# A change to a kernel

A Trainium2 kernel in raw Bass. Each change is traced through the code before it is run; then its result is given, and at the end why.

## The inputs

From the reference program:

~~~python
D_MODEL = 1024
BATCH = 1
SEQ = 2048
DEPTH = 1
DEC_BATCH = 8
DEC_SEQ = 4
PAST_LEN = 4096
PAGE_SIZE = 128
HEAD_DIM = 64
D_ATT = D_MODEL // 2
N_HEADS = D_ATT // HEAD_DIM
N_KV_HEADS = 2
IDX_HEADS = 4
IDX_DIM = 64
TOPK_MAX = 256
Q_BLOCK = 128
N_BUCKETS = 32
MAX_DISTANCE = 128
D_SSD = D_MODEL - D_ATT
SSD_HEAD_DIM = 64
SSD_HEADS = D_SSD // SSD_HEAD_DIM
SSD_GROUPS = 2
D_STATE = 64
CONV_W = 4
CONV_DIM = D_SSD + 2 * SSD_GROUPS * D_STATE
SSD_CHUNK = 128
N_EXPERT_GROUPS = 4
EXPERTS_PER_GROUP = 8
N_EXPERTS = N_EXPERT_GROUPS * EXPERTS_PER_GROUP
TOP_K_INNER = 2
D_EXPERT = D_MODEL // 2
ROW_BLOCK = 128
EPS = 1e-6
SPLIT_SIZES = (D_ATT, N_KV_HEADS * HEAD_DIM, N_KV_HEADS * HEAD_DIM, IDX_HEADS * IDX_DIM, IDX_DIM, IDX_HEADS, D_SSD, CONV_DIM, SSD_HEADS)
IN_DIM = D_ATT + 4 * N_KV_HEADS * HEAD_DIM // 2 + IDX_HEADS * IDX_DIM + IDX_DIM + IDX_HEADS + D_SSD + CONV_DIM + SSD_HEADS
kernel_name = 'hymba_dsa_ssd_hier_moe_step'
~~~

The reference program's inputs, by name, type and shape:

~~~text
x_prompt: float32 [1, 2048, 1024]
x_sample: float32 [8, 4, 1024]
cache_k: float32 [1, 320, 128, 2, 64]
cache_v: float32 [1, 320, 128, 2, 64]
cache_kidx: float32 [1, 320, 128, 64]
state_conv: float32 [1, 8, 3, 768]
state_ssm: float32 [1, 8, 8, 64, 64]
page_table: int32 [8, 32]
rel_bias: float32 [32, 8]
norm1_w: float32 [1, 1024]
w_in: float32 [1, 1024, 2380]
conv_w: float32 [1, 4, 768]
conv_b: float32 [1, 768]
dt_bias: float32 [1, 8]
a_log: float32 [1, 8]
d_skip: float32 [1, 8]
ssd_norm_w: float32 [1, 512]
w_out: float32 [1, 1024, 1024]
norm2_w: float32 [1, 1024]
w_router_group: float32 [1, 1024, 4]
b_router_group: float32 [1, 4]
w_router_expert: float32 [1, 1024, 32]
b_router_expert: float32 [1, 32]
w_gate: float32 [1, 32, 1024, 512]
w_up: float32 [1, 32, 1024, 512]
w_down: float32 [1, 32, 512, 1024]
norm_f_w: float32 [1024]
~~~

## The kernel

This version passes the check below. Parts that the changes do not touch are left out, as marked.

~~~python
from contextlib import ExitStack
import numpy as np
import concourse.bass as bass
from concourse import mybir
F32 = mybir.dt.float32
I32 = mybir.dt.int32
U32 = mybir.dt.uint32
BF16 = mybir.dt.bfloat16
ALU = mybir.AluOpType
ACT = mybir.ActivationFunctionType
AX = mybir.AxisListType
ds = bass.ds
P = 128
D = 1024
KD = D // P
SEQ = 2048
DEC_B, DEC_T = 8, 4
DEC = DEC_B * DEC_T
TOK = SEQ + DEC
TILES = SEQ // P
PAST = 4096
PAGE = 128
NPAGE = PAST // PAGE
KEYS_DEC = PAST + DEC_T
HD = 64
HEADS, KVH, IDXH = 8, 2, 4
TOPK = 256
SSD_H, SSD_G, STATE = 8, 2, 64
CONV_DIM = 768
CT = CONV_DIM // P
XBC0, Z0, DT0 = 1604, 1092, 2372
IN_DIM = 2380
WV0, WI0, WD0, WQI0, WKI0, WZ0, WX0 = 640, 768, 772, 780, 1036, 1100, 1612
NEXP = 32
NGRP = 4
DE = 512
EPS = 1e-6
NEG = -1.0e30
LOW = -1.0e37
LEAD = 64
BR = 32
SHIFT = BR.bit_length() - 1
UPE = LEAD // BR
UNITS = NEXP * UPE
LEAST = 2
UNSURE = (UNITS + LEAST * NEXP) * BR
MAXS = LEAST * NEXP + 2 * -(-(TOK - LEAD - LEAST * BR) // BR)
GROUP = 4
GW = GROUP * P
NG = TILES // GROUP
# ... lines 51 to 56 stand in the diff
MASKN = GW * (NG - 1)
MASKW = sum(GW * (NG - 2) + P * (s + 1) for s in range(GROUP))
def rel_bucket(dist):
    n = np.maximum(dist, 0)
    part = (np.log(np.maximum(n, 1).astype(np.float32) / np.float32(16)) / np.float32(np.log(8.0)) * np.float32(16))
    return np.where(n < 16, n, np.minimum(16 + part.astype(np.int32), 31))
def constants():
    c = {}
    r = np.arange(P)
    c["ident"] = np.eye(P)
    c["upto"] = r[:, None] <= r[None, :]
    c["before"] = r[:, None] < r[None, :]
    c["neg_after"] = np.where(r[:, None] <= r[None, :], 0.0, NEG)
    d = np.arange(DEC)
    same = d[:, None] // DEC_T == d[None, :] // DEC_T
    pad = np.zeros((P, 4 * DEC))
    pad[:DEC, 0:DEC] = same & (d[:, None] <= d[None, :])
    pad[:DEC, DEC:2 * DEC] = same
    pad[:DEC, 2 * DEC:3 * DEC] = np.where(same & (d[:, None] <= d[None, :]), 0.0, NEG)
    pad[:DEC, 3 * DEC:3 * DEC + DEC_B] = d[:, None] // DEC_T == np.arange(DEC_B)[None, :]
    c["dec"] = pad
    c["qpos"] = r[:, None] + P * np.arange(TILES)[None, :]
    rel = np.zeros((P, 384))
    dist = 255 - np.arange(383)
    rel[rel_bucket(dist), np.arange(383)] = 1.0
    rel[BUCKETS:] = 0
    c["bucket_prompt"] = rel
    near = np.zeros((P, NEAR))
    mt = np.zeros((P, DEC_T))
    for t in range(DEC_T):
        key = KEYS_DEC - NEAR + np.arange(NEAR)
        near[t * BUCKETS + rel_bucket(PAST + t - key), np.arange(NEAR)] = 1.0
        mt[t * BUCKETS:(t + 1) * BUCKETS, t] = 1.0
    c["bucket_dec"] = near
    c["t_of_row"] = mt
    c["t_mod"] = r[:, None] % DEC_T == np.arange(DEC_T)[None, :]
    c["dec_adm"] = np.where(np.arange(DEC_T)[None, :] > r[:, None], LOW, 0.0)
    c["dec_adm_t"] = np.where(r[:, None] > np.arange(DEC_T)[None, :], LOW, 0.0)
    c["same_row"] = r[:, None] % DEC == r[None, :] % DEC
    c["seg_before"] = c["same_row"] & (r[:, None] // DEC < r[None, :] // DEC)
    c["p_mod"] = np.stack([r, r % 32, r // 32, r // 64], 1)
    c["iota_e"] = np.broadcast_to(np.arange(NEXP), (P, NEXP))
    c["grp_of_e"] = np.broadcast_to(np.arange(NEXP) // 8, (P, NEXP))
    c["bit_f"] = np.broadcast_to(np.append(2.0 ** np.arange(BITS - 1, -1, -1), 0), (P, BITS + 1))
    tok = r[:, None] + P * np.arange(TILES + 1)[None, :]
    c["tok"] = tok
    cols, at = {}, 0
    arrays = []
    for k, v in c.items():
        v = np.asarray(v, np.float32)
        cols[k] = (at, at + v.shape[1])
        at += v.shape[1]
        arrays.append(v)
    return np.ascontiguousarray(np.concatenate(arrays, 1)), cols
CONST, CCOL = constants()
ROWK = 8
PER = P * ROWK // PAGE
MG = NPAGE // PER
PSEG = PAST // MG
SEG = PSEG + DEC_T
def picks():
    r, c = np.arange(P), np.arange(P)
    p = {}
    shift = np.zeros((P, P + DEC - DEC_T))
    for m in range(MG):
        for h in range(IDXH):
            for t in range(DEC_T):
                shift[32 * m + DEC_T * h + t, DEC - DEC_T + 32 * m + t] = 1.0
    p["shift"] = shift
    p["page"] = r[:, None] // (PAGE // ROWK) == np.arange(PER)[None, :]
    p["row"] = r[:, None] % (PAGE // ROWK)
    p["adm"] = np.where(r[:, None] < 3 * DEC, -3.0e38, np.where(np.arange(DEC_T)[None, :] > r[:, None] % DEC_T, LOW, 0.0))
    p["row_of"] = (r[:, None] // 32 == c[None, :] // 32) & (r[:, None] % DEC_T == c[None, :] % DEC_T)
    p["seq"] = r[:, None] % 32 // DEC_T == np.arange(DEC_B)[None, :]
    cols, at = {}, 0
    for k, v in p.items():
        cols[k] = (at, at + v.shape[1])
        at += v.shape[1]
    return np.ascontiguousarray(np.concatenate([np.asarray(v, np.float32) for v in p.values()], 1)), cols
PICK, PK = picks()
# ... lines 137 to 140 left out
class Alloc:
# ... lines 142 to 154 left out
    def sem(self, name):
        sem = self.nc.alloc_semaphore(name=f"{self.stage}_{name}")
        self.sems.append(sem)
        return sem
# ... lines 159 to 162 left out
def load_gate_up(sp, io, buf, e, sem):
    for n, name in enumerate(("w_gate", "w_up")):
        sp.dma_start(buf[:, :, n, :], io[name][0, e].rearrange("(k p) f -> p k f", p=P)).then_inc(sem, 16)
def load_down(sp, io, buf, e, sem):
    sp.dma_start(buf[:], io["w_down"][0, e].rearrange("(k p) f -> p k f", p=P)).then_inc(sem, 16)
# ... lines 168 to 174 left out
def project(nc, io, keep):
    with Alloc(nc, "pj") as a:
# ... lines 177 to 192 left out
        half = a.sb("half", [P, GROUP])
# ... lines 194 to 332 left out
        def _(pool):
            pool.memset(half[:], -0.5)
            pool.memset(halo[:], 0.0).then_inc(powd, 1)
            pool.wait_ge(powd, 1)
            def normalise(g, parts, subs):
                pool.wait_ge(mean, g + 1)
                pool.tensor_tensor(rstd[0:parts, :], ms[0:parts, :], half[0:parts, :], ALU.pow).then_inc(powd, 1)
# ... lines 340 to 370 left out
        def _(v):
# ... lines 372 to 415 left out
            def index_scores(h, s):
                row = row_of(h, s)
                for kc in range(h + 1):
                    wd = width(h, s, kc)
                    dst = row[:, GW * kc:GW * kc + wd]
                    v.drain()
                    if kc == h:
                        if s:
                            v.memset(dst[:, 0:P * s], 0.0)
                        v.tensor_scalar(dst[:, P * s:wd], keep["before"], LOW, None, ALU.mult)
                    for hd in range(IDXH):
# ... lines 427 to 429 left out
                        if kc < h and hd == 0:
                            v.tensor_scalar(dst, rl[:, hd, 0:wd], weight, None, ALU.mult).then_inc(sc_ok, 1)
                        else:
                            v.scalar_tensor_tensor(dst, rl[:, hd, 0:wd], weight, dst, ALU.mult, ALU.add).then_inc(sc_ok, 1)
# ... lines 434 to 569 left out
        def _(act_e):
# ... lines 571 to 601 left out
            def silu(g, m):
                act_e.wait_ge(conved_p if m % 2 else conved_v, CT // 2 * g + m // 2 + 1)
                buf = act[:, m % 2, :]
                act_e.activation(buf, buf, ACT.Silu).then_inc(silud, 1)
# ... lines 606 to 668 left out
        def _(pe):
# ... lines 670 to 696 left out
            def index_products(h, s, kc):
                wd = width(h, s, kc)
                b = blocks_before(h, s, kc)
                for h0 in (0, 2):
                    if b:
                        pe.wait_ge(relu_ok, IDXH * (b - 1) + h0 + 2)
                    for hd in (h0, h0 + 1):
                        hs = slice(HD * (hd % 2), HD * (hd % 2) + HD)
                        bank = (rw if hd < 2 else zp)[hd % 2]
                        pe.matmul(bank[:, 0:wd], qis[hs, hd // 2, P * s:P * s + P], keep["kiT"][hs, GW * kc:GW * kc + wd],
# ... lines 707 to 784 left out
def ssd_prompt(nc, io, keep):
    with Alloc(nc, "sp") as a:
# ... lines 787 to 789 left out
        after = a.sb("after", [P, P])
        ident_b, mask_b = a.sb("ident_b", [P, P], BF16), a.sb("mask_b", [P, P], BF16)
        half = a.sb("half", [P, 2])
# ... lines 793 to 834 left out
        def _(sp):
# ... lines 836 to 850 left out
            for c in range(NC):
                if 2 <= c < 2 + DEC_B:
                    b = c - 2
                    for half in range(2):
                        sp.dma_start(keep["raw"][:, b, half, :].rearrange("q (g n) -> q g n", g=2),
                                     io["state_ssm"][0, b].rearrange("(g c h) p n -> c (h p) g n", g=2, c=2)[half]).then_inc(keep["raw_in"], 16)
# ... lines 857 to 874 left out
        def _(pool):
            pool.memset(half[:], -0.5)
            pool.wait_ge(prep_v, 4)
            def power(c):
                pool.wait_ge(ms_ok, c + 1)
                pool.tensor_tensor(rstd[:], ms[:], half[:], ALU.pow).then_inc(pow_ok, 1)
# ... lines 881 to 900 left out
        def _(s):
# ... lines 902 to 918 left out
            def decays(c, half):
                s.wait_ge(seg_ok, c + 2)
                s.wait_ge(yd_ok, max(c, 1) if isinstance(c, int) else c)
                for n in range(2):
                    s.activation(dec[:, half, 4 * n:4 * n + 4, :], seg[n][:].rearrange("p (h i) -> p h i", i=P), ACT.Exp).then_inc(dec_ok, 1)
# ... lines 924 to 1130 left out
def ssd_sample(nc, io, keep):
    with Alloc(nc, "sd") as a:
# ... lines 1133 to 1180 left out
        def _(pool):
# ... lines 1182 to 1186 left out
            pool.tensor_tensor(rstd[:], ms[:], keep["half"][0:R, 0:2], ALU.pow).then_inc(pow_ok, 1)
# ... lines 1188 to 1343 left out
def score_sample(nc, io, keep):
    with Alloc(nc, "ss") as a:
# ... lines 1346 to 1413 left out
        def _(v):
# ... lines 1415 to 1422 left out
            for half in range(2):
                for h in range(IDXH):
                    hs = slice(HD * (h % 2), HD * (h % 2) + HD)
                    v.tensor_copy(qib[HD * half:HD * half + HD, :, T * h:T * h + T], keep["qiTd"][hs, h // 2, :].rearrange("p (b t) -> p b t", t=T))
# ... lines 1427 to 1587 left out
def attend_prompt(nc, io, keep):
    with Alloc(nc, "ap") as a:
# ... lines 1590 to 1655 left out
        def use_half(n, half):
            j, c = order[n]
            return piece0[j] + len(pieces(TILE[j])) * c + 2 * n + half
        def before(use):
            for n in range(FIRST):
                for half in range(2):
                    if use_half(n, half) == use:
                        return relu_ok, IDXH * n + 2 * half + 2
# ... lines 1664 to 1824 left out
                    v.tensor_scalar(dst[:, P * s:w], keep["before"], LOW, None, ALU.mult)
# ... lines 1826 to 1985 left out
        def _(pe):
# ... lines 1987 to 1990 left out
            def index_half(n, half):
                s, kc, w = index_block(n)
                use = use_half(n, half)
                if kc == 0 and half == 0:
                    pe.wait_ge(qi_in[s], 16)
                free(use)
                for h in (2 * half, 2 * half + 1):
# ... lines 1998 to 2326 left out
def mix_out(nc, io, keep):
    with Alloc(nc, "mo") as a:
# ... lines 2329 to 2398 left out
        def _(sp):
# ... lines 2400 to 2427 left out
            for t in range(NT):
# ... lines 2429 to 2444 left out
                if t == 3:
                    load_gate_up(sp, io, keep["ew_gu"], 0, keep["ew_gu_in"])
                if t == 6:
                    load_down(sp, io, keep["ew_d"], 0, keep["ew_d_in"])
        @block.gpsimd
        def _(pool):
            with pool.Fori(0, TILES) as t:
                pool.wait_ge(sm["ms_ok"], t + 1)
                pool.tensor_tensor(rstd[:], ms[:], keep["half"][:, 0:1], ALU.pow).then_inc(sm["pow_ok"], 1)
            pool.wait_ge(sm["ms_ok"], NT)
            pool.tensor_tensor(rstd[0:DEC, :], ms[0:DEC, :], keep["half"][0:DEC, 0:1], ALU.pow).then_inc(sm["pow_ok"], 1)
# ... lines 2456 to 2640 left out
            pe.wait_ge(keep["wo_in"], 16 * (KD + 4))
            pe.wait_ge(sm["xn_ok"], 1)
            pe.sem_inc(sm["near_ok"], 2)
            def unit_map(u, par):
                q = slice(0, rows_of(u))
                pe.wait_ge(sm["one_ok"], u + 2)
                pe.sem_inc(sm["go"], 1)
                for k in range(2):
                    mm = pe.matmul(pm[0:BR, 0:UNITS], oneof[q, par, k, :], oneunit[q, par, k].rearrange("p e u -> p (e u)"),
                                   start=isinstance(u, int) and u == 0 and k == 0, stop=isinstance(u, int) and u == TILES and k == 1)
                mm.then_inc(sm["near_ok"], 1)
            def logits(u):
                q = slice(0, rows_of(u))
                pe.wait_ge(sm["xt_ok"], u + 1)
                pe.sem_inc(sm["go"], 1)
                for k in range(KD):
                    mm = pe.matmul(pl[q, 0:LG], xnT[:, k, q], wr[:, k, :], start=(k == 0), stop=(k == KD - 1))
                mm.then_inc(sm["l_ok"], 1)
            def step(t, par, project, route, late):
                if isinstance(t, int) and t == 1:
                    pe.wait_ge(sm["w_in"], 16 * 4)
                if project:
                    rows = rows_of(t)
                    r = slice(0, rows)
                    if rows == DEC:
                        pe.wait_ge(sm["cd_in"], 16)
                        for k in range(4):
                            mm = pe.transpose(tp[:, k * P:k * P + DEC], catd[:, k * P:(k + 1) * P], ident[r, r])
                        mm.then_inc(sm["cd_t"], 1)
                        pe.wait_ge(sm["cd_ok"], 1)
                    else:
                        pe.wait_ge(c_in[par], 8 * (t - par) + 16)
                    if not (isinstance(t, int) and t < 2):
                        pe.wait_ge(sm["h_ok"], t - 1)
                    for n in range(2):
                        if n and route:
                            logits(t - 2)
                        for k in range(KD):
                            if n == 0 and k == 4:
                                pe.wait_ge(sm["ct_ok"], t + 1)
                                pe.sem_inc(sm["go"], 1)
                            att = catT[:, par, k - 4, r] if k >= 4 else catdT[:, k, :] if rows == DEC else catA[:, par, k, :]
                            mm = pe.matmul(po[par][n][r, :], att, wo[:, k, 512 * n:512 * n + 512], start=(k == 0), stop=(k == KD - 1))
                    mm.then_inc(sm["o_ok"], 1)
                elif route:
                    logits(t - 2)
                if route:
                    q = slice(0, rows_of(t - 2))
                    pe.wait_ge(sm["a_ok"], t - 1)
                    pe.sem_inc(sm["go"], 1)
                    pe.matmul(pr[q, 0:NEXP], keep["before"][q, q], A[q, :], start=True, stop=False)
                    pe.matmul(pr[q, 0:NEXP], ones[:, q], Asum[:], start=False, stop=True).then_inc(sm["r_ok"], 1)
                if late:
                    unit_map(t - 3, 1 - par)
            over_steps(pe, step)
            pe.wait_ge(sm["r_cp"], NT)
            pe.matmul(pr[:, 64:64 + NEXP], ones[:], Asum[:], start=True, stop=True).then_inc(sm["tot_ok"], 1)
            unit_map(TILES, TILES % 2)
            for i in range(2 * NT):
                r = slice(0, rows_of(i // 2))
                pe.wait_ge(sm["oh_ok"], i + 1)
                mm = pe.matmul(pl[0:BR, 0:MAXS], onerow[r, i // 2, i % 2, :], oneblk[r, i, :], start=(i == 0), stop=(i == 2 * NT - 1))
            mm.then_inc(sm["map_ok"], 1)
def h_ring(keep, n):
    return (keep["kT"], keep["kiT"])[n // 2][:, D * (n % 2):D * (n % 2) + D]
def final_norm(keep):
    return keep["V"][:].rearrange("p t d -> p (t d)")[:, 0:D]
def experts(nc, io, keep):
    with Alloc(nc, "ex") as a:
        wgu = [keep["ew_gu"], a.sb("wgu", [P, KD, 2, DE]), keep["wo"][:].rearrange("p k (n f) -> p k n f", n=2)]
        wd = [keep["ew_d"], a.sb("wd", [P, DE // P, D])]
        rows = keep["rows"]
        cur = [a.sb(f"cur{n}", [P, 1], I32) for n in range(2)]
        xgF, xg1, xgS = a.sb("xgF", [P, UPE, D // 4]), a.sb("xg1", [P, D // 4]), a.sb("xgS", [P, D // 4])
        xTF, xTS = a.sb("xTF", [P, KD, UPE, BR]), a.sb("xTS", [P, KD, BR])
        sgF, hidF = a.sb("sgF", [P, DE // 2]), a.sb("hidF", [P, DE // 2])
        sgS, hidS = a.sb("sgS", [P, DE // 4]), a.sb("hidS", [P, DE // 4])
        hTF, hTS = a.sb("hTF", [P, 2, 2, LEAD]), a.sb("hTS", [P, 4, BR])
        yF, yS = a.sb("yF", [P, D // 2]), a.sb("yS", [P, D // 4])
        pguF, phF, pyF, pguS, phS, pyS = (a.ps(n) for n in ("pguF", "phF", "pyF", "pguS", "phS", "pyS"))
        names = ("xgF_in", "xF_ok", "began", "guF_ok", "sgF_ok", "hidF_ok", "hF_t", "hF_ok", "yF_ok", "yF_cp", "yF_st",
                 "xgS_in", "xS_ok", "guS_ok", "sgS_ok", "hidS_ok", "hS_t", "hS_ok", "yS_ok", "yS_cp", "yS_st", "go")
        sm = {n: a.sem(n) for n in names}
        gu_in = [keep["ew_gu_in"], a.sem("gu_in1"), a.sem("gu_in2")]
# ... lines 2725 to 2730 stand in the diff
            hi = eng.value_load(keep["blocks"][0:1, e + 1:e + 2], min_val=LEAST * (e + 1), max_val=MAXS - LEAST * (NEXP - e - 1))
            return eng.Fori(lo + 1, hi)
# ... lines 2733 to 2745 stand in the diff
            for e in range(2, NEXP):
                if e + 1 < NEXP:
                    gate_up(e + 1)
                down(e)
            for t in range(4):
                sp.dma_start(h_ring(keep, t)[:], io["h"][t * P:t * P + P, :]).then_inc(keep["h_in"][t], 16)
            sp.dma_start(final_norm(keep), io["norm_f_w"].unsqueeze(0).to_broadcast([P, D])).then_inc(keep["nf_in"], 16)
        @block.gpsimd
        def _(pool):
            def gather_first(e):
                for u in range(UPE):
                    pool.indirect_dma_start(xgF[:, u, :], None, quarters, bass.IndirectOffsetOnAxis(ap=rows[:, UPE * e + u:UPE * e + u + 1], axis=0)).then_inc(sm["xgF_in"], 16)
            gather_first(0)
            for e in range(NEXP):
                lo = first_small(pool, e)
                if e:
                    pool.wait_ge(sm["xF_ok"], e + 1)
                pool.tensor_copy(cur[0][:], rows[:, ds(lo + UNITS, 1)])
                pool.drain()
                pool.indirect_dma_start(xg1[:], None, quarters, bass.IndirectOffsetOnAxis(ap=cur[0][:, 0:1], axis=0)).then_inc(sm["xgS_in"], 16)
                if e + 1 < NEXP:
                    if e == 0:
                        pool.wait_ge(sm["xF_ok"], 1)
                    gather_first(e + 1)
                with more_small(pool, e, lo) as b:
                    pool.wait_ge(sm["xS_ok"], b)
                    pool.tensor_copy(cur[1][:], rows[:, ds(b + UNITS, 1)])
                    pool.drain()
                    pool.indirect_dma_start(xgS[:], None, quarters, bass.IndirectOffsetOnAxis(ap=cur[1][:, 0:1], axis=0)).then_inc(sm["xgS_in"], 16)
        @block.scalar
        def _(s):
            s.sem_inc(sm["yS_st"], 16)
            s.sem_inc(sm["yS_cp"], 1)
            def gate_small(b):
                s.wait_ge(sm["guS_ok"], 4 * b + 4)
                s.activation(sgS[:], pguS[:, 0:DE // 4], ACT.Silu).then_inc(sm["sgS_ok"], 1)
            def turned_small(b):
                s.wait_ge(sm["hS_t"], b + 1)
                s.activation(hTS[:], phS[:, 0:P].rearrange("p (k t) -> p k t", k=4), ACT.Copy).then_inc(sm["hS_ok"], 1)
            def copy_small(before):
                s.wait_ge(sm["yS_ok"], 4 * before)
                s.wait_ge(sm["yS_st"], 16 * before)
                s.activation(yS[:], pyS[:, 0:D // 4], ACT.Copy).then_inc(sm["yS_cp"], 1)
            def store_small(before):
                row = s.snap(before * BR + (UNITS - 1) * BR)
                s.wait_ge(sm["yS_cp"], before + 1)
                s.dma_start(io["yslot"][ds(row, BR), :].rearrange("r (q c) -> q r c", q=4), yS[:]).then_inc(sm["yS_st"], 16)
            for e in range(NEXP):
                lo = first_small(s, e)
                s.wait_ge(sm["guF_ok"], 2 * e + 2)
                s.activation(sgF[:], pguF[:, 0:DE // 2], ACT.Silu).then_inc(sm["sgF_ok"], 1)
                if e:
                    copy_small(lo)
                s.wait_ge(sm["hF_t"], e + 1)
                s.activation(hTF[:], phF[:, 0:2 * P].rearrange("p (k h t) -> p k h t", k=2, h=2), ACT.Copy).then_inc(sm["hF_ok"], 1)
                if e:
                    store_small(lo)
                gate_small(lo)
                s.wait_ge(sm["yF_ok"], 2 * e + 2)
                if e:
                    s.wait_ge(sm["yF_st"], 16 * e)
                s.activation(yF[:], pyF[:], ACT.Copy).then_inc(sm["yF_cp"], 1)
                turned_small(lo)
                s.wait_ge(sm["yF_cp"], e + 1)
                s.dma_start(io["yslot"][LEAD * e:LEAD * e + LEAD, :].rearrange("r (t c) -> t r c", t=2), yF[:]).then_inc(sm["yF_st"], 16)
                with more_small(s, e, lo) as b:
                    gate_small(b)
                    copy_small(b)
                    turned_small(b)
                    store_small(b)
            n = first_small(s, NEXP)
            copy_small(n)
            store_small(n)
            s.wait_ge(sm["yF_st"], 16 * NEXP)
            s.wait_ge(sm["yS_st"], n * 16 + 16)
            s.sem_inc(sm["go"], 1)
        @block.vector
        def _(v):
            def turn_first(e):
                v.wait_ge(sm["xgF_in"], 16 * UPE * (e + 1))
                v.transpose(xTF[:].rearrange("p k h t -> p h k t"), xgF[:].rearrange("p h (k t) -> p h k t", t=32)).then_inc(sm["xF_ok"], 1)
            def hidden_small(b):
                v.wait_ge(sm["sgS_ok"], b + 1)
                v.tensor_tensor(hidS[:], sgS[:], pguS[:, DE // 4:DE // 2], ALU.mult).then_inc(sm["hidS_ok"], 1)
            turn_first(0)
            for e in range(NEXP):
                lo = first_small(v, e)
                v.wait_ge(sm["xgS_in"], 16 * lo + 16)
                v.transpose(xTS[:], xg1[:].rearrange("p (k t) -> p k t", t=32)).then_inc(sm["xS_ok"], 1)
                v.wait_ge(sm["sgF_ok"], e + 1)
                v.tensor_tensor(hidF[:], sgF[:], pguF[:, DE // 2:DE], ALU.mult).then_inc(sm["hidF_ok"], 1)
                if e + 1 < NEXP:
                    turn_first(e + 1)
                hidden_small(lo)
                with more_small(v, e, lo) as b:
                    v.wait_ge(sm["xgS_in"], 16 * b + 16)
                    v.transpose(xTS[:], xgS[:].rearrange("p (k t) -> p k t", t=32)).then_inc(sm["xS_ok"], 1)
                    hidden_small(b)
        @block.tensor
# ... lines 2845 to 2851 stand in the diff
                        mm = pe.matmul(pguF[LEAD * t:LEAD * t + LEAD, :], xTF[:, k, :, :], wgu[e % 3][:, k, :, 256 * t:256 * t + 256], start=(k == 0), stop=(k == KD - 1))
                        if k == KD - 1:
                            mm.then_inc(sm["guF_ok"], 1)
                        elif k == 0 and t == 0:
                            mm.then_inc(sm["began"], 1)
            def turn(e):
                pe.wait_ge(sm["hidF_ok"], e + 1)
                for k in range(2):
# ... lines 2860 to 2866 stand in the diff
                for k in range(4):
                    for t in range(2):
                        mm = pe.matmul(pyF[LEAD * t:LEAD * t + LEAD, :], hTF[:, k % 2, k // 2, :], wd[e % 2][:, k, 512 * t:512 * t + 512], start=(k == 0), stop=(k == 3))
                        if k == 3:
                            mm.then_inc(sm["yF_ok"], 1)
            def gate_up_small(e):
                for k in range(KD):
                    for q in range(4):
                        mm = pe.matmul(pguS[BR * q:BR * q + BR, 0:DE // 2], xTS[:, k, :], wgu[e % 3][:, k, :, P * q:P * q + P], start=(k == 0), stop=(k == KD - 1))
                        if k == KD - 1:
                            mm.then_inc(sm["guS_ok"], 1)
            def turn_small(b):
                pe.wait_ge(sm["hidS_ok"], b + 1)
                pe.transpose(phS[:, 0:P], hidS[:], ident).then_inc(sm["hS_t"], 1)
            def down_small(before, e):
                pe.wait_ge(sm["hS_ok"], before)
                pe.wait_ge(sm["yS_cp"], before)
                for k in range(4):
                    for q in range(4):
                        mm = pe.matmul(pyS[BR * q:BR * q + BR, 0:D // 4], hTS[:, k, :], wd[e % 2][:, k, 256 * q:256 * q + 256], start=(k == 0), stop=(k == 3))
                        if k == 3:
                            mm.then_inc(sm["yS_ok"], 1)
            for e in range(NEXP):
                lo = first_small(pe, e)
                gate_up(e)
                if e:
                    down_small(lo, e - 1)
                turn(e)
                pe.wait_ge(sm["xS_ok"], lo + 1)
                gate_up_small(e)
                down(e)
                turn_small(lo)
                with more_small(pe, e, lo) as b:
                    pe.wait_ge(sm["xS_ok"], b + 1)
                    gate_up_small(e)
                    down_small(b, e)
                    turn_small(b)
            n = first_small(pe, NEXP)
            down_small(n, NEXP - 1)
def combine(nc, io, keep):
    with Alloc(nc, "co") as a:
        NT, NB = TILES + 1, 4
        ya, yb, o = (a.sb(n, [P, NB, D]) for n in ("ya", "yb", "o"))
        junk = a.sb("junk", [P, D])
        nf = final_norm(keep)
        ssq, ms, rstd = (a.sb(n, [P, NB]) for n in ("ssq", "ms", "rstd"))
        mixed, sq_ok, ms_ok, pow_ok, o_ok = (a.sem(n) for n in ("mixed", "sq_ok", "ms_ok", "pow_ok", "o_ok"))
        h_in = keep["h_in"]
        y_in, st = ([a.sem(f"{n}{i}") for i in range(NB)] for n in ("y_in", "st"))
        block = a.block()
        def rows_of(t):
            return P if t < TILES else DEC
        @block.sync
        def _(sp):
            def load(t):
                rows = rows_of(t)
                sp.dma_start(h_ring(keep, t % NB)[0:rows, :], io["h"][t * P:t * P + rows, :]).then_inc(h_in[t % NB], 16)
            for t in range(NB, NT):
                sp.wait_ge(o_ok, t - NB + 1)
                load(t)
        @block.gpsimd
        def _(pool):
            def gather(t):
                rows = rows_of(t)
                for k, dst in enumerate((ya, yb)):
                    pool.indirect_dma_start(dst[0:rows, t % NB, :], None, io["yslot"],
                                            bass.IndirectOffsetOnAxis(ap=keep["slot"][0:rows, 2 * t + k:2 * t + k + 1], axis=0)).then_inc(y_in[t % NB], 16)
            for t in range(NB):
                gather(t)
            for t in range(NT):
                r, n = slice(0, rows_of(t)), t % NB
                pool.wait_ge(ms_ok, t + 1)
                if t >= NB:
                    pool.wait_ge(o_ok, t - NB + 1)
                pool.tensor_tensor(rstd[r, n:n + 1], ms[r, n:n + 1], keep["half"][r, 0:1], ALU.pow).then_inc(pow_ok, 1)
                if t + NB < NT:
                    gather(t + NB)
        @block.scalar
        def _(s):
            def store(t):
# ... lines 2947 to 2997 left out
INPUTS = ["x_prompt", "x_sample", "cache_k", "cache_v", "cache_kidx", "state_conv", "state_ssm", "page_table", "rel_bias",
          "norm1_w", "w_in", "conv_w", "conv_b", "dt_bias", "a_log", "d_skip", "ssd_norm_w", "w_out", "norm2_w",
          "w_router_group", "b_router_group", "w_router_expert", "b_router_expert", "w_gate", "w_up", "w_down", "norm_f_w"]
# ... lines 3001 to 3010 left out
def trunk_step(nc, io, stages=99):
# ... lines 3012 to 3014 left out
    with Alloc(nc, "keep") as a:
        keep = {
# ... lines 3017 to 3022 left out
            "half": a.sb("half", [P, 32]),
# ... lines 3024 to 3037 left out
        with Alloc(nc, "ini") as b:
# ... lines 3039 to 3044 left out
            def _(v):
                v.memset(keep["dtr"][:], 0.0)
                v.memset(keep["half"][:], -0.5)
# ... lines 3048 to 3066 left out
        with Alloc(nc, "out") as c:
# ... lines 3068 to 3070 left out
            with Alloc(nc, "pre") as b:
                keep["rows"] = b.sb("rows", [P, UNITS + MAXS], I32)
                keep["wo"], keep["wo_in"] = b.sb("wo", [P, KD, D]), b.sem("wo_in")
                keep["ew_gu_in"], keep["ew_d_in"] = b.sem("ew_gu_in"), b.sem("ew_d_in")
                if "attend_sample" in names:
                    attend_sample(nc, io, keep)
                with Alloc(nc, "pre_down") as d:
                    keep["ew_gu"], keep["ew_d"] = d.sb("wgu", [P, KD, 2, DE]), d.sb("wd", [P, DE // P, D])
# ... lines 3079 to 3090 left out
    io, arrays = {}, {}
# ... lines 3092 to 3094 left out
        io[name] = nc.dram_tensor(f"in_{name}", arr.shape, _mybir.dt.from_np(arr.dtype), kind="ExternalInput").ap()
    for name, arr in (("const", CONST), ("pick", PICK), ("keyrow", KEYROW), ("bitrow", BITROW)):
        arrays[f"in_{name}"] = arr
        io[name] = nc.dram_tensor(f"in_{name}", arr.shape, _mybir.dt.from_np(arr.dtype), kind="ExternalInput").ap()
    for name, shape in OUTPUTS:
        io[name] = nc.dram_tensor(f"out_{name}", shape, _mybir.dt.float32, kind="ExternalOutput").ap()
# ... lines 3101 to 3103 left out
~~~

## The check

Each version is built for the chip and then run in the instruction-level simulator with its race detector on. The run must end, and the outputs must be finite and agree with the reference within bounds. A version can fail by a data race, a semaphore race, a deadlock, NaN or inf, wrong values, a read of memory that it has not written, or a refusal by the build. The simulator fills memory that was never written with NaN and refuses most reads of bytes that still belong to an earlier tile. The race detector takes semaphore waits and drains, with what follows from them, as order. Queue order serves between TensorE's matmuls and transposes, except in the row-tile case below; on another engine it does not order a compute instruction's write after an earlier compute instruction's read, whatever the distance. It also counts as data races, when nothing orders them, two engines on one PSUM bank and 32-partition quadrant, reads included; two matmuls from different row tiles of one tiling mode into one bank and quadrant; and two Pool instructions in which different Q7 cores both read or both write the same 16 partitions, the cores being counted from each operand's start partition. A wait on an engine's compute instruction covers its earlier compute instructions. Most reads of SBUF or PSUM bytes last written under another tensor's name are refused, padding included.

## Change 1, to the kernel above

~~~diff
--- before.py
+++ after.py
@@ -51,6 +51,7 @@
 BUCKETS = 32
 BITS = 31
 FREE = 2
+GU_PIECES, D_PIECES, IN_FLIGHT = 16, 8, 4
 NEAR = 132
 SHARE = 2
 MINE = GROUP - SHARE
@@ -2725,6 +2726,10 @@
         d_in = [keep["ew_d_in"], a.sem("d_in")]
         block = a.block()
         quarters = io["xn2"].rearrange("r (q c) -> (r q) c", q=4)
+        def gu_before(e):
+            return 16 * GU_PIECES * (e // 3) - (0 if e % 3 else 16 * (GU_PIECES - 2) * min(e, 1))
+        def d_before(e):
+            return 16 * D_PIECES * (e // 2) - (0 if e % 2 else 16 * (D_PIECES - 1) * min(e, 1))
         def first_small(eng, e):
             return eng.value_load(keep["blocks"][0:1, e:e + 1], min_val=LEAST * e, max_val=MAXS - LEAST * (NEXP - e))
         def more_small(eng, e, lo):
@@ -2733,13 +2738,23 @@
         @block.sync
         def _(sp):
             def gate_up(e):
+                buf, landed, had = wgu[e % 3], gu_in[e % 3], gu_before(e)
                 if e >= 3:
                     sp.wait_ge(sm["began"], e - 1)
-                load_gate_up(sp, io, wgu[e % 3], e, gu_in[e % 3])
+                for i in range(GU_PIECES):
+                    name, k = ("w_gate", "w_up")[i % 2], i // 2
+                    if i >= IN_FLIGHT:
+                        sp.wait_ge(landed, had + 16 * (i - IN_FLIGHT + 1))
+                    sp.dma_start(buf[:, k, i % 2, :], io[name][0, e, P * k:P * k + P, :]).then_inc(landed, 16)
             def down(e):
+                buf, landed, had = wd[e % 2], d_in[e % 2], d_before(e)
                 if e >= 2:
                     sp.wait_ge(sm["hF_t"], e)
-                load_down(sp, io, wd[e % 2], e, d_in[e % 2])
+                for i in range(D_PIECES):
+                    k, half = i // 2, 512 * (i % 2)
+                    if i >= IN_FLIGHT:
+                        sp.wait_ge(landed, had + 16 * (i - IN_FLIGHT + 1))
+                    sp.dma_start(buf[:, k, half:half + 512], io["w_down"][0, e, P * k:P * k + P, half:half + 512]).then_inc(landed, 16)
             gate_up(1)
             down(1)
             gate_up(2)
@@ -2845,7 +2860,7 @@
         def _(pe):
             ident = keep["ident"]
             def gate_up(e):
-                pe.wait_ge(gu_in[e % 3], 32 * (e // 3 + 1))
+                pe.wait_ge(gu_in[e % 3], gu_before(e + 3))
                 pe.wait_ge(sm["xF_ok"], e + 1)
                 for k in range(KD):
                     for t in range(2):
@@ -2860,7 +2875,7 @@
                     mm = pe.transpose(phF[:, k * P:(k + 1) * P], hidF[:, k * P:(k + 1) * P], ident)
                 mm.then_inc(sm["hF_t"], 1)
             def down(e):
-                pe.wait_ge(d_in[e % 2], 16 * (e // 2 + 1))
+                pe.wait_ge(d_in[e % 2], d_before(e + 2))
                 pe.wait_ge(sm["hF_ok"], e + 1)
                 if e:
                     pe.wait_ge(sm["yF_cp"], e)
~~~

### Trace

1. The diff, hunk by hunk.
   - Constants: `GU_PIECES, D_PIECES, IN_FLIGHT = 16, 8, 4`.
   - `gu_before` and `d_before`: semaphore bases for `gu_in[e % 3]` and `d_in[e % 2]`.
   - SP `gate_up`: two large DMAs become 16 pieces into `wgu[e % 3]`, with waits on `landed` between them.
   - SP `down`: one DMA becomes 8 pieces into `wd[e % 2]`, paced in the same way.
   - PE `gate_up`: the wait becomes `gu_before(e + 3)`.
   - PE `down`: the wait becomes `d_before(e + 2)`.

2. Do the bases count what is really posted? Expert 0 is loaded in `mix_out` by the old helpers. `load_gate_up` posts 2 x 16 = 32 and `load_down` posts 16.
   - `gu_before(0)` = 0 and `gu_before(3)` = 256 - 224 = 32, which matches expert 0.
   - `gu_before(6)` = 512 - 224 = 288 = 32 + 256.
   - Slots 1 and 2: `gu_before(1)` = `gu_before(2)` = 0, `gu_before(4)` = 256, and `gu_before(31)` = 2560 after ten loads.
   - PE at e = 31 waits for `gu_before(34)` = 2816 = 11 x 256, with experts 1, 4, ..., 31 being 11 loads.
   - `d_before(2)` = 128 - 112 = 16, `d_before(4)` = 144, `d_before(1)` = 0, `d_before(3)` = 128. PE at e = 31 waits for `d_before(33)` = 2048 = 16 loads x 128.
   
   All totals agree, so PE always waits for the full sum of its slot.

3. Do the pieces cover the same bytes? For i = 0..15, `name` alternates gate and up, k = i // 2 runs 0..7, and the destination is `buf[:, k, i % 2, :]`, [128, 512]. The source is `io[name][0, e, P * k:P * k + P, :]`, rows 128k to 128k + 127. This equals the old `"(k p) f -> p k f"` placement: i = 0 gives k 0 gate, i = 7 gives k 3 up, i = 15 gives k 7 up. For `down`, i = 0..7 gives k 0..3 and `half` 0 or 512, each [128, 512], covering `wd` [128, 4, 1024]. Slot 2 is the rearranged view of `keep["wo"]`, four-dimensional like the others. Both sides are float32 with partitions in dim 0 and no cast, so the operands are legal on the SP queue.

4. Is a buffer overwritten while it is still read? `gate_up(3)` keeps `sp.wait_ge(sm["began"], e - 1)`, which is `began` >= 2. That increment is posted by the first matmul of PE's `gate_up(1)`, issued after `gate_up_small(0)` and its loop for expert 0. A wait on it covers PE's earlier instructions, so slot 0 is free. A middle trip, e = 16, waits for 15, posted at the start of expert 14, after expert 13's reads of slot 1. `down(2)` waits for `hF_t` >= 2, posted by `turn(1)` after `down_small(lo, 0)`, the last reader of `wd[0]`. These guards stand before piece 0 and cover all pieces, so the weights themselves are not raced.

5. Can the new pacing waits hang? SP waits only for pieces it has already issued. At i = 4 the target is `had + 16` with 64 posted or pending, and at i = 15 it is `had + 192` with 240 pending or posted. Every target is reachable. The cross-engine waits are the old ones, and loads still come in the order `gate_up(1)`, `down(1)`, `gate_up(2)`, then `gate_up(3)`, `down(2)`. No cycle appears.

6. What does each pacing wait identify? Take `gate_up(1)`: `landed` = `gu_in[1]`, `had` = 0. SP issues pieces 0, 1, 2 and 3 with no wait between them, each with `.then_inc(landed, 16)`. Then, at i = 4, it executes `sp.wait_ge(landed, had + 16 * (i - IN_FLIGHT + 1))`, which is >= 16, while up to 64 can arrive.
   The question is whether only piece 0 can meet that value. A [128, 512] piece uses k = 16 SDMA engines, each posting its own +1. The Trainium skill's DMA page says that two DMAs in flight sharing one semaphore let a later DMA's early completions fill the count for an earlier one, and asks for one semaphore per in-flight slot. It also says that completion is not FIFO per issuing engine. Piece 0 may therefore contribute 10 and piece 1 contribute 6. Different increments can meet this wait.

7. Does a later line remove the ambiguity? At i = 5 the target is 32 with pieces 0..4 issued (80 possible), at i = 15 it is 192 with pieces 0..14 issued (240 possible). No wait in the loop takes the complete issued sum. PE's wait for 256 does take it, but after the ambiguous waits and on another engine. The same occurs in `down`: at i = 4 the target is 16 with 64 possible, and at i = 7 it is 64 with 112 possible. For slot 0 at e = 3, the base 32 is complete, yet the target 48 again has four pieces pending.

8. Does the ambiguity harm data? SP uses these waits only to limit issue; pieces write disjoint bytes, and PE reads after the full sum. Wrong weights do not follow. The listed fault is independent of data use, however: a wait that different increments can meet is itself a semaphore race.

9. How do nearby shared semaphores differ? Before the change SP issued gate and up on one semaphore, but the only printed wait was for both, 32 at a time. `gather_first` issues `UPE` = 2 DMAs on `xgF_in`, and the vector engine waits for `16 * UPE * (e + 1)`, the complete sum; the next pair is held by `xF_ok`. The small gathers are held by `xS_ok` or by `xF_ok`, which follows the previous use. `combine` separates its four in-flight loads as `y_in[t % NB]` and `h_in[t % NB]`. The partial-sum wait with four DMAs pending is new here.

10. Weighing: bases, coverage, buffer reuse and progress all close. The partial waits on `gu_in` and `d_in` do not close, and they occur from the first `gate_up(1)` on every run. The forecast is a semaphore race at the wait before piece 4. The remaining doubt is whether the detector treats one queue's DMAs as landing in order, which the Trainium skill denies.

Verdict before the run: it fails with a semaphore race (chance of passing: 17 in 100).

### Result

The version failed with a semaphore race.

~~~text
SemaphoreRace: SP (I-17636) waits for semaphore $149 ex_gu_in1 >= 16, which can be met by SP (I-17631) (incremented it to 16) and also by SP (I-17634) (incremented it to 64): on hardware the wait may pass after either.
~~~

## Trying a fix

Steps 6 and 7 found this: `$149 ex_gu_in1 >= 16` is `gate_up(1)`'s wait at i = 4, and 16 and 64 are the counts after pieces 0 and 3. `down` repeats the slip. Each wait must take the whole issued sum, which needs no further semaphores.

~~~diff
--- before.py
+++ after.py
@@ -2744,6 +2744,6 @@
                 for i in range(GU_PIECES):
                     name, k = ("w_gate", "w_up")[i % 2], i // 2
-                    if i >= IN_FLIGHT:
-                        sp.wait_ge(landed, had + 16 * (i - IN_FLIGHT + 1))
+                    if i and i % IN_FLIGHT == 0:
+                        sp.wait_ge(landed, had + 16 * i)
                     sp.dma_start(buf[:, k, i % 2, :], io[name][0, e, P * k:P * k + P, :]).then_inc(landed, 16)
             def down(e):
@@ -2753,6 +2753,6 @@
                 for i in range(D_PIECES):
                     k, half = i // 2, 512 * (i % 2)
-                    if i >= IN_FLIGHT:
-                        sp.wait_ge(landed, had + 16 * (i - IN_FLIGHT + 1))
+                    if i and i % IN_FLIGHT == 0:
+                        sp.wait_ge(landed, had + 16 * i)
                     sp.dma_start(buf[:, k, half:half + 512], io["w_down"][0, e, P * k:P * k + P, half:half + 512]).then_inc(landed, 16)
             gate_up(1)
~~~

The waits become `had` + 64, 128 and 192 for `gate_up` and `had` + 64 for `down`, each the exact issued sum, so every later increment follows the wait. At most four pieces are pending per load. Reuse of a slot follows PE's full wait through `began` or `hF_t`, so the bases hold. The targets name only issued pieces, so no deadlock arises. A hidden fault between the pieces and other work is the small remaining risk. Chance of passing: 92 in 100.

The patched version passed the check.

The run confirms that waits for the complete issued sum clear the reported race. The message named only `gate_up`'s wait; that `down` had the same fault is read from the code, and its hunk was not tested alone. The patched version was not run on a chip. The sentence "Each wait must take the whole issued sum" above is too strong: a semaphore per piece in flight would also do. The patch cures the race but orders more than needed, giving up the rolling window: piece 4 now awaits pieces 1 to 3 too.

## Why change 1 failed

The message gives the deciding rule, and the Trainium skill's DMA page supports it: DMAs in flight that share a semaphore can fill each other's counts. Before the change PE waited for gate and up together, and `down` was one DMA. By the code, this fault would not make the loaded weights wrong on a chip: an early pass only puts more DMAs in flight. The checker alone objects; no chip run is shown.

The trace in hindsight. The forecast was right. Step 6 decided it. Step 9 is false where it says the small gathers are held by `xF_ok`, "which follows the previous use". `turn_first(e)` posts `xF_ok` = e + 1 before the vector engine's `more_small` loop of expert e - 1, which runs at least once since `LEAST` is 2. So it is not `xF_ok` that keeps the last `xgS` gather and the next `xg1` gather apart on `xgS_in`. That code stands in the patched version too; the pass settles nothing about it on a chip. The result settles step 10's doubt for this wait: this checker does not take the increments of the DMAs that SP issues on one queue as landing in order here.

To carry over. When a large DMA is split into paced pieces, compare each wait's target with every increment of that semaphore that is not ordered after the wait. If the target leaves some of them out, and those are not ordered after the increments that it counts either, then either raise it to the full sum, at the price of draining the pieces in flight, or give those pieces separate semaphores, even where the wait only limits issue.
